# A change to a kernel

A Trainium2 kernel in raw Bass. Each change is traced through the code before it is run; then its result is given, and at the end why.

## The inputs

From the reference program:

~~~python
D_MODEL = 1024
BATCH = 1
SEQ = 128
DEPTH = 2
DEC_BATCH = 1
DEC_SEQ = 512
PAST_LEN = 128
GRID_W = 64
D_A = D_MODEL
FOURIER_GROUPS = 4
FOURIER_GROUP_DIM = D_A // FOURIER_GROUPS
D_B = D_MODEL
CONV_K = 3
FC_IN = 2 * D_A + 4 * D_B
SSD_EXPAND = 2
SSD_D_INNER = SSD_EXPAND * D_MODEL
SSD_HEAD_DIM = 64
SSD_HEADS = SSD_D_INNER // SSD_HEAD_DIM
SSD_GROUPS = 8
SSD_D_STATE = 128
SSD_CONV_DIM = SSD_D_INNER + 2 * SSD_GROUPS * SSD_D_STATE
SSD_IN = SSD_D_INNER + SSD_CONV_DIM + 2 * SSD_HEADS
CHUNK = 128
EPS = 1e-6
kernel_name = "hybrid_fourier_shortconv_ssd_diffusion_step"
_drawn_inputs = setup_inputs
def setup_inputs(seed: int = 0) -> dict:
    key = jax.random.key(seed)
    ks = jax.random.split(key, 24)
    nrm = lambda k, shape, s: jax.random.normal(k, shape, jnp.float32) * s
    ne = (DEPTH + 1) // 2
    no = DEPTH // 2
    dt0 = jnp.exp(jax.random.uniform(ks[14], (no, 2, SSD_HEADS), jnp.float32,
                                     minval=math.log(1e-3), maxval=math.log(1e-1)))
    return {
        "x_prompt": nrm(ks[0], (BATCH, SEQ, D_MODEL), 1.0),
        "x_sample": nrm(ks[1], (DEC_BATCH, DEC_SEQ, D_MODEL), 1.0),
        "state_ssm": nrm(ks[2], (DEC_BATCH, no, 2, SSD_HEADS, SSD_HEAD_DIM, SSD_D_STATE), 0.3),
        "c": nrm(ks[3], (DEC_BATCH, D_MODEL), 1.0),
        "c_ctx": nrm(ks[4], (D_MODEL,), 1.0),
        "w_mod": nrm(ks[5], (DEPTH, D_MODEL, 3 * D_MODEL), D_MODEL ** -0.5),
        "b_mod": nrm(ks[6], (DEPTH, 3 * D_MODEL), 0.02),
        "norm_g": 1.0 + nrm(ks[7], (DEPTH, D_MODEL), 0.02),
        "fc_w_in": nrm(ks[8], (ne, D_MODEL, FC_IN), D_MODEL ** -0.5),
        "fc_conv_w": nrm(ks[9], (ne, CONV_K, D_B), CONV_K ** -0.5),
        "fc_w_out": nrm(ks[10], (ne, D_A + D_B, D_MODEL), (D_A + D_B) ** -0.5),
        "ssd_w_in": nrm(ks[11], (no, D_MODEL, SSD_IN), D_MODEL ** -0.5),
        "ssd_conv_w": nrm(ks[12], (no, CONV_K, SSD_CONV_DIM), CONV_K ** -0.5),
        "ssd_conv_b": nrm(ks[13], (no, SSD_CONV_DIM), 0.02),
        "ssd_dt_bias": dt0 + jnp.log(-jnp.expm1(-dt0)),
        "ssd_a_log": jnp.log(jax.random.uniform(ks[15], (no, 2, SSD_HEADS), jnp.float32, minval=1.0, maxval=16.0)),
        "ssd_d": 1.0 + nrm(ks[16], (no, SSD_HEADS), 0.1),
        "ssd_norm_g": 1.0 + nrm(ks[17], (no, SSD_D_INNER), 0.02),
        "ssd_w_out": nrm(ks[18], (no, SSD_D_INNER, D_MODEL), SSD_D_INNER ** -0.5),
        "final_norm_g": 1.0 + nrm(ks[19], (D_MODEL,), 0.02),
    }
def setup_inputs(seed=0):
    import zlib
    import numpy as np
    out = dict(_drawn_inputs(seed))
    spreads = {}
    factors = {'ssd_d': 4.353, 'ssd_norm_g': 6.856, 'final_norm_g': 2.801}
    for name, (base, spread) in spreads.items():
        noise = np.random.default_rng([zlib.crc32(name.encode()), seed]).standard_normal(out[name].shape)
        drawn = base * np.exp(spread * noise) if base else spread * noise
        out[name] = jnp.asarray(drawn.astype(out[name].dtype))
    for name, factor in factors.items():
        out[name] = (out[name] * factor).astype(out[name].dtype)
    return out
~~~

## The kernel

This version passes the check below. Parts that the changes do not touch are left out, as marked.

~~~python
from contextlib import ExitStack
import concourse.bass as bass
from concourse import mybir
F32 = mybir.dt.float32
F32R = mybir.dt.float32r
ALU = mybir.AluOpType
ACT = mybir.ActivationFunctionType
P = 128
D = 1024
KT = D // P
LAT, CTX = 512, 128
TOK = LAT + CTX
# ... lines 13 to 23 left out
G = 8
# ... lines 25 to 30 left out
class Chain:
    def __init__(self, eng, sem, base=0):
        self.eng, self.sem, self.base, self.n = eng, sem, base, 0
    def tick(self, ins):
        self.n += 1
        ins.then_inc(self.sem, 1)
    def sync(self):
        self.eng.wait_ge(self.sem, self.base + self.n)
def build_step(nc, A, outs):
    y_prompt, y_sample, new_state = outs
    mod_scr = nc.dram_tensor("mod_scr", (4, 2, D), F32, kind="Internal").ap()
    x1_scr = nc.dram_tensor("x1_scr", (P, NT * D), F32, kind="Internal").ap()
    l_scr = nc.dram_tensor("l_scr", (64, TOK), F32, kind="Internal").ap()
# ... lines 44 to 46 left out
    wm_src = [A["w_mod"][l].rearrange("(p t) n -> p t n", t=KT) for l in range(2)]
    wout_src = [A[n][0].rearrange("(k p) n -> p k n", p=P) for n in ("fc_w_out", "ssd_w_out")]
    ctx = ExitStack()
    with ctx:
        def sb(name, shape, dt=F32):
            return ctx.enter_context(nc.sbuf_tensor(name, shape, dt))
        def sem(name):
            return ctx.enter_context(nc.semaphore(name))
        PS = ctx.enter_context(nc.psum_tensor("PS", [P, 8, 512], F32))
# ... lines 56 to 59 left out
        h_hi = sb("h_hi", [P, KT, TOK], F32R)
        h_lo = sb("h_lo", [P, KT, TOK], F32R)
# ... lines 62 to 65 left out
        group_sum = cst[:, 3 * P:3 * P + 2]
        ones = sb("ones", [P, P])
        cond = sb("cond", [P, 2, KT])
        par1 = sb("par1", [P, P])
        par2 = sb("par2", [P, 72])
        ss_mod = sb("ss_mod", [P, 2, 2, KT])
# ... lines 72 to 77 left out
        def carve(off, *dims):
            n = 1
            for d in dims:
                n *= d
            assert off + n <= NBIG, (off, dims)
            v = big[:, off:off + n]
            if len(dims) == 2:
                return v.rearrange("p (a b) -> p a b", a=dims[0])
            if len(dims) == 3:
                return v.rearrange("p (a b c) -> p a b c", a=dims[0], b=dims[1])
            if len(dims) == 4:
                return v.rearrange("p (a b c d) -> p a b c d", a=dims[0], b=dims[1], c=dims[2])
            return v
        x = carve(0, NT, D)
        yT = carve(5120, 16, TOK)
# ... lines 93 to 99 stand in the diff
        mod_sb = carve(25220, 2, 512)
        praw = carve(21504 + 2048, 2, P)
        praw3 = carve(23808, P)
# ... lines 103 to 116 left out
        bias_rows = carve(20480, D)
        xn1 = carve(5120, 2, D)
        xT1 = carve(5120 + 2048, KT, TOK)
        gtmp = carve(25100, 2, 512)
        fin_g = carve(17408, D)
        sq_junk = carve(15360, 2, D)
        dtw_raw = carve(24000, KT, 64)
# ... lines 124 to 154 left out
        GT = take(G, GTW)
        CPG = take(G, 16)
# ... lines 157 to 164 left out
        d_in = carve(12400 + 4416, HEADS)
        landed = [sem(f"landed{i}") for i in range(RING)]
        hi_ready, lo_ready, unit_used = sem("hi_ready"), sem("lo_ready"), sem("unit_used")
# ... lines 168 to 174 stand in the diff
        cond_ready, ones_ready, par_T, par_ready = sem("cond_ready"), sem("ones_ready"), sem("par_T"), sem("par_ready")
        sq_done, ms_done, rstd_done, xn_done = sem("sq_done"), sem("ms_done"), sem("rstd_done"), sem("xn_done")
        xt_ready, xt_done, v_done, hh_done, h_ready = sem("xt_ready"), sem("xt_done"), sem("v_done"), sem("hh_done"), sem("h_ready")
        h_odd_ready = sem("h_odd_ready")
        xtb_done = sem("xtb_done")
        fdone, ub_ready, gd_ready, q_ready, ab_act, ab_dve = sem("fdone"), sem("ub_ready"), sem("gd_ready"), sem("q_ready"), sem("ab_act"), sem("ab_dve")
        ld_ready, ya_done, dft_landed = sem("ld_ready"), sem("ya_done"), sem("dft_landed")
        conv_step, yb_done = sem("conv_step"), sem("yb_done")
        modw_landed, acc_step, red_ready, row_copied, row_stored, bias_landed = (
            sem("modw_landed"), sem("acc_step"), sem("red_ready"), sem("row_copied"), sem("row_stored"), sem("bias_landed"))
        bias_zeroed = sem("bias_zeroed")
        x_back, gate_landed = sem("x_back"), sem("gate_landed")
        yh_done, yl_done, y_even_used = sem("yh_done"), sem("yl_done"), sem("y_even_used")
        out_ready, out_evac, x_updated = sem("out_ready"), sem("out_evac"), sem("x_updated")
        p3_landed, stored = sem("p3_landed"), sem("stored")
        mod_step = sem("mod_step")
        exponent_ready = sem("exponent_ready")
        w_done, w_full = sem("w_done"), sem("w_full")
        cpg_ready, cp0_ready, dt_rows = sem("cpg_ready"), sem("cp0_ready"), sem("dt_rows")
        (dtw_landed, tot_copied, bc_landed, dtw_hi, dtw_lo, dtp_ready, cum_ready, lt_ready, tab_dve, tab_act, tables_ready) = (sem(n) for n in (
            "dtw_landed", "tot_copied", "bc_landed", "dtw_hi", "dtw_lo", "dtp_ready", "cum_ready", "lt_ready", "tab_dve", "tab_act", "tables_ready"))
        (proj_free, z_ready, zth_done, cen_done, tap_step, th_done, conv_done, grp_done) = (sem(n) for n in (
            "proj_free", "z_ready", "zth_done", "cen_done", "tap_step", "th_done", "conv_done", "grp_done"))
        (tr_ready, tok_done, h0_landed, h_T, hs0_done, cb_ready, cbm_done, xw_done, st_ready, st_done, hd_done) = (sem(n) for n in (
            "tr_ready", "tok_done", "h0_landed", "h_T", "hs0_done", "cb_ready", "cbm_done", "xw_done", "st_ready", "st_done", "hd_done"))
        (sc_ready, sc_done, small_stored, m_done, exp_done, g_done, y_ready, t_done, pool_step, u_done, a_step, gz_done) = (sem(n) for n in (
            "sc_ready", "sc_done", "small_stored", "m_done", "exp_done", "g_done", "y_ready", "t_done", "pool_step", "u_done", "a_step", "gz_done"))
        (sqy_done, msy_done, ry_done, yn_done, ytr_ready, yt_done, fg_landed, fin_done) = (sem(n) for n in (
            "sqy_done", "msy_done", "ry_done", "yn_done", "ytr_ready", "yt_done", "fg_landed", "fin_done"))
        y_stored = [sem(f"y_stored{i}") for i in range(2)]
        lfb_landed = [sem(f"lfb_landed{i}") for i in range(2)]
        block = ctx.enter_context(nc.Block())
        def split_hi(act, u, slot):
            act.wait_ge(landed[slot], 16 * (u // RING + 1) if isinstance(u, int) else u[1])
            un = u if isinstance(u, int) else u[0]
            if not isinstance(u, int) or u >= RING:
                act.wait_ge(unit_used, un - (RING - 1))
            act.activation(w_hi[:, slot, :], raw_w[:, slot, :], ACT.Copy).then_inc(hi_ready, 1)
        def split_lo(dve, u, slot):
            un = u if isinstance(u, int) else u[0]
            dve.wait_ge(hi_ready, un + 1)
            dve.tensor_tensor(w_lo[:, slot, :], raw_w[:, slot, :], w_hi[:, slot, :].bitcast(F32),
                              ALU.subtract).then_inc(lo_ready, 1)
# ... lines 218 to 226 left out
        def h_wait(eng, layer, kt):
            eng.wait_ge(h_odd_ready if kt % 2 else h_ready, KT // 2 * layer + kt // 2 + 1)
        def channel_tile(pe, slot, pair):
            for kt in range(KT):
                ws = slice(kt * P, (kt + 1) * P)
                for n, (w, h) in enumerate(((w_hi, h_hi), (w_hi, h_lo), (w_lo, h_hi))):
                    for s in range(2):
                        mm = pe.matmul(PS[:, 2 * pair + s, 0:HALF], w[:, slot, ws], h[:, kt, s * HALF:(s + 1) * HALF],
                                       start=(kt == 0 and n == 0), stop=(kt == KT - 1 and n == 2))
            mm.then_inc(unit_used, 1)
        def norm_act(act):
            junk = carve(20480, D)
            for t in range(NT + 2):
                if t < NT:
                    act.wait_ge(x_landed[t], 16)
                    if t:
                        act.wait_ge(sq_done, t)
                    act.activation(junk, x[:, t, :], ACT.Square, accum_out=ssq[:, t:t + 1]).then_inc(sq_done, 1)
                if t >= 2:
                    act.wait_ge(xt_ready, t - 1)
                    b = 2 * (t % 2)
                    act.activation(xT0[:, :, (t - 2) * P:(t - 1) * P],
                                   PS[:, b:b + 2, :].rearrange("p b (k n) -> p (b k) n", n=P),
                                   ACT.Copy).then_inc(xt_done, 1)
        def norm_pool(pool, layer):
            for t in range(NT):
                n = NT * layer + t
                pool.wait_ge(sq_done, n + 1)
                pool.tensor_scalar(rstd[:, n:n + 1], ssq[:, n:n + 1], 1.0 / D, EPS, ALU.mult, ALU.add).then_inc(ms_done, 1)
                pool.wait_ge(ms_done, n + 1)
                pool.tensor_tensor(rstd[:, n:n + 1], rstd[:, n:n + 1], half_neg[:, :], ALU.pow).then_inc(rstd_done, 1)
        def norm_dve_tile(dve, layer, xnb, t):
            n = NT * layer + t
            dve.wait_ge(rstd_done, n + 1)
            if t >= 2:
                dve.wait_ge(xt_ready, n - 1)
            dve.tensor_scalar(xnb[:, t % 2, :], x[:, t, :], rstd[:, n:n + 1], None, ALU.mult).then_inc(xn_done, 1)
        def norm_pe_tile(pe, t):
            pe.wait_ge(xn_done, t + 1)
            if t >= 2:
                pe.wait_ge(xt_done, t - 1)
            b = 2 * (t % 2)
            for k in range(KT):
# ... lines 270 to 295 stand in the diff
                pool.tensor_tensor(h_lo[:, k, :], xT0[:, k, :], h_hi[:, k, :].bitcast(F32), ALU.subtract).then_inc(h_odd_ready, 1)
        def h_act(act, k):
            act.wait_ge(v_done, 2 * (k + 1))
            act.activation(h_hi[:, k, :], xT0[:, k, :], ACT.Copy).then_inc(hh_done, 1)
# ... lines 300 to 316 left out
        def out_split_dst(layer, q):
            if q in RING_STEPS[layer]:
                return y_hi[:, q % 2, :], y_lo[:, q % 2, :]
            return h_hi[:, q - 8, :], h_lo[:, q - 8, :]
# ... lines 321 to 332 left out
        def y_split_act(act, layer, q):
# ... lines 334 to 338 left out
            act.activation(out_split_dst(layer, q)[0], out_src(layer, q), ACT.Copy).then_inc(yh_done, 1)
        def y_split_dve(dve, layer, q):
            dve.wait_ge(yh_done, SPLIT_BASE[layer] + SPLITS[layer].index(q) + 1)
            hi, lo = out_split_dst(layer, q)
            dve.tensor_tensor(lo, out_src(layer, q), hi.bitcast(F32), ALU.subtract).then_inc(yl_done, 1)
# ... lines 344 to 354 left out
        def residual(dve, layer, hh, t):
# ... lines 356 to 366 left out
            dve.tensor_tensor(gtmp[:, t % 2, :], PS[:, (5 * hh + t) % 8, :], gate[:, int(t == NT - 1), 512 * hh:512 * hh + 512],
                              ALU.mult).then_inc(out_evac, 1)
            dve.wait_ge(out_evac, 10 * layer + 5 * hh + t + 1)
            xs = x[:, t, 512 * hh:512 * hh + 512]
            dve.tensor_tensor(xs, xs, gtmp[:, t % 2, :], ALU.add).then_inc(x_updated, 1)
# ... lines 372 to 398 left out
        def out_pe(pe, layer):
            u0 = (OUT0, OUT1)[layer]
            steps = list(range(24)) if layer == 0 else list(range(16)) + list(range(24, 32))
            for q in steps:
                hh, kt = q // 16, q % 16
                first, last = ((0, 15), (0, 15) if layer == 0 else (8, 7))[hh]
                if layer == 0 and q == 20:
                    pe.wait_ge(p3_landed, 16)
                    pe.wait_ge(out_evac, 4)
                    pe.transpose(PS[:, 3, 0:32], praw3[0:32, :], ident[0:32, 0:32]).then_inc(mod_T, 1)
# ... lines 409 to 453 left out
        def tile_square_act(act, t):
            junk = carve(17408, D)
# ... lines 456 to 458 left out
        def tile_mod_act(act, t):
# ... lines 460 to 462 left out
            for k in range(4):
                e = act.activation(xT1[:, k, t * P:(t + 1) * P], PS[:, TPAIR[t], k * P:(k + 1) * P], ACT.Identity,
                                   bias=ss_mod[:, 0, c, k:k + 1], scale=ss_mod[:, 1, c, k:k + 1])
            e.then_inc(xt_done, 1)
        def tile_hi_act(act, t):
            act.wait_ge(xt_done, NT + t + 1)
            act.wait_ge(xtb_done, t + 1)
            act.activation(h_hi[:, :, t * P:(t + 1) * P], xT1[:, :, t * P:(t + 1) * P], ACT.Copy).then_inc(hh_done, 1)
        def tile_mod_dve(dve, t):
# ... lines 472 to 474 left out
            for k in range(4, KT):
                e = dve.tensor_scalar(xT1[:, k, t * P:(t + 1) * P], PS[:, TPAIR[t] + 1, (k - 4) * P:(k - 3) * P],
                                      ss_mod[:, 1, c, k:k + 1], ss_mod[:, 0, c, k:k + 1], ALU.mult, ALU.add)
            e.then_inc(xtb_done, 1)
        def tile_lo(eng, t, k0, done):
            eng.wait_ge(hh_done, KT + t + 1)
            ks, ts = slice(k0, k0 + 4), slice(t * P, (t + 1) * P)
            eng.tensor_tensor(h_lo[:, ks, ts], xT1[:, ks, ts], h_hi[:, ks, ts].bitcast(F32), ALU.subtract).then_inc(done, 1)
        def tile_wait(pe, t):
            pe.wait_ge(h_ready, KT // 2 + t + 1)
            pe.wait_ge(h_odd_ready, KT // 2 + t + 1)
        def tail_act(act):
# ... lines 487 to 496 left out
            out_next_unit(act, split_hi, OUT0 + 12)
            tile_mod_act(act, 3)
            out_next_unit(act, split_hi, OUT0 + 13)
            tile_square_act(act, 4)
            tile_hi_act(act, 3)
            tile_mod_act(act, 4)
            tile_hi_act(act, 4)
# ... lines 504 to 510 stand in the diff
            residual(dve, 0, 1, 0)
            norm_dve_tile(dve, 1, xn1, 0)
            residual(dve, 0, 1, 1)
            tile_mod_dve(dve, 0)
            norm_dve_tile(dve, 1, xn1, 1)
            tile_lo(dve, 0, 0, h_ready)
            residual(dve, 0, 1, 2)
            tile_mod_dve(dve, 1)
            norm_dve_tile(dve, 1, xn1, 2)
            tile_lo(dve, 1, 0, h_ready)
            residual(dve, 0, 1, 3)
            tile_mod_dve(dve, 2)
            norm_dve_tile(dve, 1, xn1, 3)
            tile_lo(dve, 2, 0, h_ready)
            out_next_unit(dve, split_lo, OUT0 + 12)
            residual(dve, 0, 1, 4)
            tile_mod_dve(dve, 3)
            out_next_unit(dve, split_lo, OUT0 + 13)
            norm_dve_tile(dve, 1, xn1, 4)
            tile_lo(dve, 3, 0, h_ready)
            conv_params_dve(dve)
            tile_mod_dve(dve, 4)
            tile_lo(dve, 4, 0, h_ready)
            out_next_unit(dve, split_lo, OUT0 + 14)
            out_next_unit(dve, split_lo, OUT0 + 15)
        def tail_pool(pool):
            for t in range(NT):
                n = NT + t
                pool.wait_ge(sq_done, n + 1)
                pool.tensor_scalar(rstd[:, n:n + 1], ssq[:, n:n + 1], 1.0 / D, EPS, ALU.mult, ALU.add).then_inc(ms_done, 1)
# ... lines 541 to 545 left out
        def early_sp(sp, j):
            if j == 4:
# ... lines 548 to 552 left out
                sp.wait_ge(cb_ready, 2 * G)
                sp.wait_ge(tr_ready, 5 * G)
                sp.wait_ge(conv_done, 4 * G)
# ... lines 556 to 562 left out
            sp.dma_start(h_lo[:, 2 * j:2 * j + 2, :].bitcast(F32), y_scr[:, 2 * j:2 * j + 2, :]).then_inc(y_back[j], 16)
        def early_act(act, k):
            act.wait_ge(y_back[k // 2], 16)
            act.activation(h_hi[:, k, :], h_lo[:, k, :].bitcast(F32), ACT.Copy).then_inc(eh_done, 1)
        def early_dve(dve, k):
            dve.wait_ge(eh_done, k + 1)
            dve.tensor_tensor(h_lo[:, k, :], h_lo[:, k, :].bitcast(F32), h_hi[:, k, :].bitcast(F32), ALU.subtract).then_inc(el_done, 1)
        def early_pe(pe, k):
            if k == 0:
                pe.wait_ge(proj_free, 9 * G)
            if k % 2 == 0:
                pe.wait_ge(lo_ready, OUT1 + k // 2 + 1)
            pe.wait_ge(el_done, k + 1)
            for t in range(4):
                out_tile(pe, 1, k, t)
        y_back = [sem(f"y_back{i}") for i in range(8)]
# ... lines 579 to 610 stand in the diff
                for n, (w, h) in enumerate(((w_hi, h_hi), (w_hi, h_lo), (w_lo, h_hi))):
# ... lines 612 to 618 stand in the diff
            for t in range(3):
                norm_pe_tile(pe, t)
            pe.wait_ge(par_landed, 16 * PAR_DMAS)
            pe.transpose(PS[:, 6, 0:P], praw[:, 0, :], ident)
            pe.transpose(PS[:, 6, P:P + 72], praw[0:72, 1, :], ident[0:72, 0:72]).then_inc(par_T, 1)
            for t in range(3, NT):
                norm_pe_tile(pe, t)
            pe.wait_ge(cond_padded, 1)
# ... lines 627 to 640 stand in the diff
                pe.wait_ge(act_freed, 4 * i + k - 1)
                channel_tile(pe, k, k % 2)
            pe.wait_ge(ub_ready, 2 * i + 2)
# ... lines 644 to 648 left out
            for b, src in enumerate((2, 3, 0, 1, None)):
                if b == 4:
                    pe.wait_ge(q_ready, i + 1)
                for kt in range(2):
                    lhs = ut[:, kt, LAT:TOK] if src is None else ub[:, kt, src * P:(src + 1) * P]
# ... lines 654 to 665 left out
        def fourier_act(act, i, first):
            for k in range(4):
                act.wait_ge(unit_used, 4 * i + k + 1)
                src = pair_view(2 if first and k == 2 else k % 2)
                if k < 2:
                    if not first:
                        act.wait_ge(gd_ready, 5 * i)
                    act.activation(halves(ut[:, k, :]), src, ACT.Copy).then_inc(act_freed, 1)
                else:
                    if not first:
                        act.wait_ge(ya_done, 2 * i)
                    act.activation(halves(sz_a[:, k - 2, :]), src, ACT.Silu).then_inc(act_freed, 1)
                split_hi(act, unit(RING, i, 4, k), k)
# ... lines 679 to 681 left out
            act.activation(d02_sb, PS[:, 4, 0:2 * HG], ACT.Copy).then_inc(q_ready, 1)
            if not first:
                act.wait_ge(ld_ready, 2 * i)
            for b, r in ((2, 0), (3, 2), (4, 4)):
                act.wait_ge(gd_ready, 5 * i + b + 1)
                both = PS[:, 4 + b % 4, 0:2 * HG].rearrange("p (c m) -> p c m", c=2)
                act.activation(ab[:, r, 0:2, :], both[:, :, 0:P], ACT.Copy)
                act.activation(ab[:, r, 2:4, :], both[:, :, P:0:-1], ACT.Copy).then_inc(ab_act, 1)
        def fourier_dve(dve, i, first):
            ch = Chain(dve, fdone, 4 * i)
            for k in range(4):
                if k < 2:
# ... lines 694 to 703 left out
                    dve.tensor_tensor(ub[:, k, 0:P], e01[:, k, 0:P], e01[:, k, P:256], ALU.add).then_inc(ub_ready, 1)
# ... lines 705 to 722 left out
            for kt in range(2):
# ... lines 724 to 729 left out
                dve.tensor_tensor(yt[:, 0, LAT:TOK], PS[:, (6, 4)[kt], 0:P], sz_a[:, kt, LAT:TOK], ALU.mult).then_inc(ya_done, 1)
# ... lines 731 to 754 left out
        def mod_pool(pool):
# ... lines 756 to 764 left out
            for n in range(16):
                chunk, tp = n // 4, n % 4
                if n == 0:
                    pool.wait_ge(h_ready, KT // 2)
                    pool.wait_ge(h_odd_ready, KT // 2)
                else:
                    pool.wait_ge(acc_step, 4 * n)
                src = wm_src[0][:, :, 2048:3072] if chunk == 0 else wm_src[1][:, :, 1024 * (chunk - 1):1024 * chunk]
                pool.dma_start(mod_w, src[:, 2 * tp:2 * tp + 2, :]).then_inc(modw_landed, 16)
# ... lines 774 to 791 left out
        def conv_act(act, i, first, last):
            for p in range(8):
                act.wait_ge(unit_used, C0 + 8 * i + p + 1)
                src = pair_view(p % 2)
                j = p % 2
                if p < 2:
# ... lines 798 to 801 left out
                    act.activation(halves(cv_c[:, j, :]), src, ACT.Copy).then_inc(act_freed, 1)
                if p == 3:
# ... lines 804 to 806 left out
                    act.activation(mod_row, PS[:, 4, :], ACT.Copy).then_inc(row_copied, 1)
                if p >= 6:
                    if not first:
                        act.wait_ge(yb_done, 2 * i)
                    act.activation(halves(sz_b[:, j, :]), src, ACT.Silu).then_inc(act_freed, 1)
                split_hi(act, unit(C0 + RING, i, 8, p), p % 4)
        def conv_dve(dve, i, first, last):
            ch = Chain(dve, conv_step, CONV_DVE * i)
            for p in range(8):
                j = p % 2
                src = pair_view(p % 2)
# ... lines 818 to 868 left out
        def lfb_load(sp, g, c, slot):
            src = l_scr.rearrange("(g r) t -> g r t", r=8)[bass.ds(g, 1), :, c * P:(c + 1) * P]
# ... lines 871 to 888 left out
        def dt_weights_act(act):
            act.wait_ge(unit_used, OUT0 + 12)
            act.wait_ge(dtw_landed, 16)
            src = dtw_raw.rearrange("p k (d g h) -> p k d g h", d=2, g=G)
# ... lines 893 to 900 left out
        def conv_params_dve(dve):
# ... lines 902 to 904 left out
            for i in range(4):
                src = p1[:, :, i:16:2] if i < 2 else p1[:, :, 16 + 8 * (i - 2):24 + 8 * (i - 2)]
# ... lines 907 to 1104 left out
        class Body:
            def __init__(self, i, par, ssd=True, proj=True):
                self.i, self.par, self.ssd, self.proj = i, par, ssd, proj
                self.g = 2 * i + par
                self.n = self.g + 1
                self.np = (par + 1) % 2
                self.static = isinstance(i, int)
            def steps(self, engine):
                for step in PROLOGUE if not self.ssd else BODY[engine] if self.proj else LAST[engine]:
                    name = step.rstrip("0123456789")
                    yield name, [int(d) for d in step[len(name):]]
            def unit(self, k):
                return 12 * self.i + (IN1 + 6 * (self.par + 1) + k), (6 * (self.par + 1) + k) % RING
            def split_unit(self, k):
                c = IN1 + 6 * (self.par + 1) + k + 4
                if self.static:
                    return c + 12 * self.i
                return (12 * self.i + c, 48 * self.i + 16 * (c // RING + 1))
            def count2(self, c):
                m = 5 * self.par + c
                return 5 * self.i + m // 2, m % 2
        def ssd_pe(pe, B):
            g, n = B.g, B.n
            b0 = 5 * g
            for ev, a in B.steps("PE"):
# ... lines 1130 to 1149 left out
                elif ev == "Z":
                    t, half = a
# ... lines 1152 to 1226 left out
        def ssd_act(act, B):
# ... lines 1228 to 1235 left out
            for ev, a in B.steps("ACT"):
# ... lines 1237 to 1244 left out
                src = pair_view(pair)
# ... lines 1246 to 1301 left out
        def ssd_dve(dve, B):
# ... lines 1303 to 1311 left out
            for ev, a in B.steps("DVE"):
# ... lines 1313 to 1321 left out
                if ev == "tap":
                    cpn = cp[:, B.np, :]
                    cv_ = cvx[:, k, :] if k < 3 else cvC[:, B.np, :]
                    src = pair_view(pair)
# ... lines 1326 to 1338 left out
                elif ev == "sz":
# ... lines 1340 to 1343 left out
                    dve.scalar_tensor_tensor(out=sz[:, k, :], in0=zth[:, k % 2, :], scalar=1.0, in1=zs,
                                             op0=ALU.add, op1=ALU.mult).then_inc(proj_free, 1)
# ... lines 1346 to 1356 left out
                elif ev == "cbm":
                    dve.wait_ge(cb_ready, 2 * g + k + 1)
                    m, src = (4, PS[:, 7, :].rearrange("p (c l) -> p c l", c=4)) if k == 0 else (1, PS[:, 5, 0:P].unsqueeze(1))
# ... lines 1360 to 1362 left out
                elif ev == "G":
# ... lines 1364 to 1372 left out
                    dve.tensor_tensor(gm[:, r, :, :], ea[:, r, :, :], wt[:, r, :, :], ALU.mult).then_inc(g_done, 1)
                elif ev == "hup":
                    dve.wait_ge(st_ready, 3 * g + k + 1)
                    dve.wait_ge(hd_done, 3 * g + k + 1)
                    dve.tensor_tensor(hs[:, k + 1, :], PS[:, (4, 5, 4)[k], :], hd, ALU.add).then_inc(st_done, 1)
                elif ev == "yt":
# ... lines 1379 to 1381 left out
                    dve.tensor_tensor(yo.rearrange("p (h q) -> p h q", h=8), PS[:, (6, 4)[k % 2], :].rearrange("p (h q) -> p h q", h=8),
                                      heads(EL, 8, k), ALU.mult).then_inc(t_done, 1)
                elif ev == "ya":
# ... lines 1385 to 1388 left out
                    dve.tensor_tensor(aa[:, r, :], PS[:, (7, 5)[k % 2], 0:256], uu[:, r, :], ALU.add).then_inc(a_step, 1)
                    dve.wait_ge(a_step, b0 + k + 1)
                    dve.tensor_tensor(aa[:, r, :], aa[:, r, :], sz[:, k, :], ALU.mult).then_inc(gz_done, 1)
        def ssd_pool(pool, B):
# ... lines 1393 to 1405 left out
            for ev, a in B.steps("Pool"):
# ... lines 1407 to 1414 left out
                elif ev == "W":
# ... lines 1416 to 1418 left out
                    pool.tensor_tensor(wt[:, r, :, :], cbm[:, 1, k, :].unsqueeze(1).to_broadcast([P, 4, P]),
                                       table(tab, DTO + 4, 4)[:, k, :].unsqueeze(2).to_broadcast([P, 4, P]), ALU.mult).then_inc(w_done, 1)
# ... lines 1421 to 1427 left out
                elif ev == "u":
# ... lines 1429 to 1435 left out
                    else:
# ... lines 1437 to 1439 left out
                        pool.tensor_tensor(uu[:, r, :], uu[:, r, :], yo[:, 0:256], ALU.add).then_inc(u_done, 1)
                elif ev == "rs":
                    pool.wait_ge(sqy_done, b0 + k + 1)
                    pool.tensor_tensor(ry[:, r:r + 1], ssy[:, r:r + 1], eps_col[:, :], ALU.add).then_inc(msy_done, 1)
# ... lines 1444 to 1451 left out
        def ssd_sp(sp, B):
            g, n = B.g, B.n
            b0 = 5 * g
            for ev, a in B.steps("SP"):
# ... lines 1456 to 1462 left out
                if ev == "ld":
                    u, slot = B.unit(k)
                    sp.wait_ge(lo_ready, u + 3)
                    if B.static and n + 1 >= G:
# ... lines 1467 to 1469 left out
                elif ev == "lfb":
                    if B.static and g == G - 1 and k >= 3:
# ... lines 1472 to 1475 left out
                elif ev == "nst":
# ... lines 1477 to 1479 left out
                    if not (B.static and g + 1 == G):
# ... lines 1481 to 1487 left out
        def all_groups(eng, part):
            part(eng, Body(-1, 1, ssd=False))
            with eng.Fori(0, 3) as i:
                part(eng, Body(i, 0))
                part(eng, Body(i, 1))
            part(eng, Body(3, 0))
            part(eng, Body(3, 1, proj=False))
        PAR_DMAS = 6
        def fc_col(u):
            if u < 16:
                i, k = u // 4, u % 4
                return (0, 0, D, D)[k] + P * (2 * i + k % 2)
            i, p = (u - 16) // 8, (u - 16) % 8
            return (3 * D, 4 * D, 2 * D, 5 * D)[p // 2] + P * (2 * i + p % 2)
# ... lines 1502 to 1507 left out
        def _(sp):
# ... lines 1509 to 1512 left out
            sp.dma_start(praw[96:128, 0, :], A["ssd_conv_b"].rearrange("a (t n) -> (a t) n", n=P)).then_inc(par_landed, 16)
            sp.dma_start(praw[0:16, 1, :], A["norm_g"].rearrange("a (t n) -> (a t) n", n=P)).then_inc(par_landed, 16)
            sp.dma_start(praw[16:40, 1, :], A["fc_conv_w"].rearrange("a k (t n) -> (a k t) n", n=P)).then_inc(par_landed, 16)
# ... lines 1516 to 1536 stand in the diff
                for k in range(4):
                    sp.wait_ge(lo_ready, 4 * i + k + 1)
                    sp.dma_start(raw_w[:, k, :], fc_src[:, :, fc_col(4 * i + 4 + k):fc_col(4 * i + 4 + k) + P]).then_inc(landed[k], 16)
            for k in range(4):
                sp.wait_ge(lo_ready, 12 + k + 1)
                sp.dma_start(raw_w[:, k, :], fc_src[:, :, fc_col(16 + k):fc_col(16 + k) + P]).then_inc(landed[k], 16)
            for i in range(4):
                for p in range(8):
                    u = C0 + 8 * i + p + 4
                    sp.wait_ge(lo_ready, u - 3)
                    if u < OUT0:
                        src = fc_src[:, :, fc_col(u):fc_col(u) + P]
                        sp.dma_start(raw_w[:, u % 4, :], src).then_inc(landed[u % 4], 16)
# ... lines 1550 to 1570 left out
            sp.dma_start(x1_scr[:, 0:4 * D], x[:, 0:4, :].rearrange("p t d -> p (t d)")).then_inc(y_stored[0], 16)
            sp.dma_start(x1_scr[:, 4 * D:5 * D], x[:, 4, :]).then_inc(y_stored[1], 16)
# ... lines 1573 to 1575 left out
            all_groups(sp, ssd_sp)
            sp.wait_ge(y_ready, 5 * G)
            sp.wait_ge(u_done, 5 * G)
# ... lines 1579 to 1581 left out
            sp.wait_ge(yt_done, 1 + 5 * G)
# ... lines 1583 to 1585 left out
            for v in range(8, N_OUT):
                sp.wait_ge(lo_ready, OUT1 + v - 3)
                out_load(sp, 1, v)
                if v == 9:
                    sp.wait_ge(yl_done, SPLIT_BASE[1] + 4)
                    sp.wait_ge(small_stored, 16 + 32 * G)
                    sp.dma_start(x[:, 0:4, :], x1_scr[:, 0:4 * D].rearrange("p (t d) -> p t d", d=D)).then_inc(x_back, 16)
                    sp.dma_start(x[:, 4, :], x1_scr[:, 4 * D:5 * D]).then_inc(x_back, 16)
# ... lines 1594 to 1605 left out
        def _(pe):
# ... lines 1607 to 1611 left out
            with pe.Fori(1, 4) as i:
                conv_pe(pe, i, False, False)
            pe.wait_ge(act_freed, 31)
# ... lines 1615 to 1621 stand in the diff
        def _(act):
# ... lines 1623 to 1641 stand in the diff
                fourier_act(act, i, False)
            conv_act(act, 0, True, False)
            for q in range(2):
                y_split_act(act, 0, q)
# ... lines 1646 to 1650 left out
            all_groups(act, ssd_act)
# ... lines 1652 to 1654 left out
                if t >= 2:
                    act.wait_ge(sq_done, 10 + t - 1)
                act.activation(sq_junk[:, t % 2, :], x[:, t, :], ACT.Square, accum_out=ssq[:, 10 + t:11 + t]).then_inc(sq_done, 1)
# ... lines 1658 to 1682 stand in the diff
                fourier_dve(dve, i, False)
            conv_dve(dve, 0, True, False)
            for q in range(2):
# ... lines 1686 to 1692 left out
            all_groups(dve, ssd_dve)
            out_dve(dve, 1)
            dve.wait_ge(fg_landed, 16)
            for t in range(NT + 1):
                if t < NT:
                    residual(dve, 1, 1, t)
                if t >= 1:
                    dve.wait_ge(rstd_done, 10 + t)
                    dve.scalar_tensor_tensor(out=x[:, t - 1, :], in0=x[:, t - 1, :], scalar=rstd[:, 9 + t:10 + t], in1=fin_g,
                                             op0=ALU.mult, op1=ALU.mult).then_inc(fin_done, 1)
        @block.gpsimd
        def _(pool):
            pool.memset(condp, 0.0).then_inc(pad_zeroed, 1)
# ... lines 1706 to 1718 left out
            all_groups(pool, ssd_pool)
            norm_pool(pool, 2)
def constants():
# ... lines 1722 to 1728 left out
    half = np.arange(P + 1)
    sin_half = np.sin(th)[:, half]
    sin_half[:, [0, P]] = 0
    grp = np.concatenate([np.cos(th)[:, half], sin_half], 1) / 16
# ... lines 1733 to 1760 left out
~~~

## The check

Each version is built for the chip and then run in the instruction-level simulator with its race detector on. The run must end, and the outputs must be finite and agree with the reference within bounds. A version can fail by a data race, a semaphore race, a deadlock, NaN or inf, wrong values, a read of memory that it has not written, or a refusal by the build. The simulator fills memory that was never written with NaN and refuses most reads of bytes that still belong to an earlier tile. The race detector takes semaphore waits and drains, with what follows from them, as order. Queue order serves between TensorE's matmuls and transposes, except in the row-tile case below; on another engine it does not order a compute instruction's write after an earlier compute instruction's read, whatever the distance. It also counts as data races, when nothing orders them, two engines on one PSUM bank and 32-partition quadrant, reads included; two matmuls from different row tiles of one tiling mode into one bank and quadrant; and two Pool instructions in which different Q7 cores both read or both write the same 16 partitions, the cores being counted from each operand's start partition. A wait on an engine's compute instruction covers its earlier compute instructions. Most reads of SBUF or PSUM bytes last written under another tensor's name are refused, padding included.

## Change 1, to the kernel above

~~~diff
--- before.py
+++ after.py
@@ -93,7 +93,7 @@
         mod_w = carve(15360, 2, D)
         acc = carve(17408, 2, D)
         gate = carve(19456, 2, D)
-        wm = [carve(5120 + 4096 * n, 2, KT, 256) for n in range(2)]
+        wm = carve(5120, KT, 2, 512)
         condp = carve(21504, KT, 32)
         xn = carve(5120 + 8192, 2, D)
         xT0 = carve(15360, KT, TOK)
@@ -168,7 +168,7 @@
         act_freed, dve_freed = sem("act_freed"), sem("dve_freed")
         cond_landed, par_landed = sem("cond_landed"), sem("par_landed")
         x_landed = [sem(f"x_landed{i}") for i in range(NT)]
-        wm_landed = [sem(f"wm_landed{i}") for i in range(2)]
+        wm_landed = [sem(f"wm_landed{i}") for i in range(4)]
         cst_landed, pad_zeroed, cond_padded, ss_step, ss_ready = (
             sem("cst_landed"), sem("pad_zeroed"), sem("cond_padded"), sem("ss_step"), sem("ss_ready"))
         wm_used, mod_copied, mod_T, mod_ready = sem("wm_used"), sem("mod_copied"), sem("mod_T"), sem("mod_ready")
@@ -270,26 +270,27 @@
                 mm = pe.transpose(PS[:, b + k // 4, (k % 4) * P:(k % 4 + 1) * P], xn[:, t % 2, k * P:(k + 1) * P], ident)
             mm.then_inc(xt_ready, 1)
         def ss_dve(dve, c):
-            ks = slice(2 * c, 2 * c + 2)
-            sel = PS[:, 7, 8 * c:8 * c + 8].rearrange("p (s k c) -> p s c k", s=2, c=2)
+            ks = slice(4 * c, 4 * c + 4)
+            sel = PS[:, 6, 0:16].rearrange("p (s k c) -> p s c k", s=2, c=2)
             dve.wait_ge(mod_T, c + 1)
             bias = par2[:, 56:72].rearrange("p (s k) -> p s k", s=2)[:, :, ks]
             for s in range(2):
-                e = dve.tensor_tensor(ss_mod[:, s, :, ks], sel[:, s], bias[:, s].unsqueeze(1).to_broadcast([P, 2, 2]), ALU.add)
+                e = dve.tensor_tensor(ss_mod[:, s, :, ks], sel[:, s], bias[:, s].unsqueeze(1).to_broadcast([P, 2, 4]), ALU.add)
             e.then_inc(ss_step, 1)
             dve.wait_ge(ss_step, c + 1)
             dve.scalar_tensor_tensor(out=ss_mod[:, 1, :, ks], in0=ss_mod[:, 1, :, ks], scalar=1.0,
-                                     in1=par2[:, ks].unsqueeze(1).to_broadcast([P, 2, 2]), op0=ALU.add, op1=ALU.mult).then_inc(ss_ready, 1)
+                                     in1=par2[:, ks].unsqueeze(1).to_broadcast([P, 2, 4]), op0=ALU.add, op1=ALU.mult).then_inc(ss_ready, 1)
         def h_dve(dve, c):
             dve.wait_ge(ss_ready, c + 1)
             if c == 0:
                 dve.wait_ge(xt_done, NT)
-            for k in (2 * c, 2 * c + 1):
+            for k in range(4 * c, 4 * c + 4):
                 for seg, (a, b) in enumerate(SEGS):
                     dve.tensor_scalar(xT0[:, k, a:b], xT0[:, k, a:b], ss_mod[:, 1, seg, k:k + 1], ss_mod[:, 0, seg, k:k + 1],
                                       ALU.mult, ALU.add).then_inc(v_done, 1)
-            dve.wait_ge(hh_done, 2 * c + 1)
-            dve.tensor_tensor(h_lo[:, 2 * c, :], xT0[:, 2 * c, :], h_hi[:, 2 * c, :].bitcast(F32), ALU.subtract).then_inc(h_ready, 1)
+                if k % 2:
+                    dve.wait_ge(hh_done, k)
+                    dve.tensor_tensor(h_lo[:, k - 1, :], xT0[:, k - 1, :], h_hi[:, k - 1, :].bitcast(F32), ALU.subtract).then_inc(h_ready, 1)
         def h_pool(pool):
             for k in range(1, KT, 2):
                 pool.wait_ge(hh_done, k + 1)
@@ -504,7 +505,7 @@
             out_next_unit(act, split_hi, OUT0 + 14)
             out_next_unit(act, split_hi, OUT0 + 15)
         def tail_dve(dve):
-            dve.wait_ge(mod_T, 5)
+            dve.wait_ge(mod_T, 3)
             dve.tensor_copy(ss_mod[:, 0], PS[:, 3, 0:16].rearrange("p (c j) -> p c j", c=2)).then_inc(mod_ready, 1)
             dve.scalar_tensor_tensor(out=ss_mod[:, 1], in0=PS[:, 3, 16:32].rearrange("p (c j) -> p c j", c=2), scalar=1.0,
                                      in1=par2[:, 8:16].unsqueeze(1).to_broadcast([P, 2, KT]), op0=ALU.add, op1=ALU.mult).then_inc(mod_ready, 1)
@@ -579,32 +580,27 @@
         ye = [cvx[:, 0, :], cvx[:, 1, :], cvx[:, 2, :], th]
         eh_done, el_done = sem("eh_done"), sem("el_done")
         def mod_pe(pe, c):
-            pe.wait_ge(wm_landed[c % 2], 32 * (c // 2) + 32)
-            if c:
-                pe.wait_ge(mod_copied, c)
             for half in range(2):
-                for q in range(4):
-                    t = 4 * half + q
-                    mm = pe.matmul(PS[32 * q:32 * q + 32, 6, :].rearrange("p (s n) -> p s n", s=2), condp[:, t, :], wm[c % 2][:, :, t, :],
-                                   start=(half == 0), stop=(half == 1))
+                pe.wait_ge(wm_landed[2 * c + half], 64)
+                for s in range(2):
+                    for q in range(4):
+                        t = 4 * half + q
+                        mm = pe.matmul(PS[32 * q:32 * q + 32, 6 + s, :], condp[:, t, :], wm[:, t, s, :],
+                                       start=(half == 0), stop=(half == 1))
             mm.then_inc(wm_used, 1)
         def mod_T_pe(pe, c):
             pe.wait_ge(mod_copied, c + 1)
-            if c:
-                pe.wait_ge(ss_step, c)
-            for j in range(4):
-                mm = pe.matmul(PS[:, 7, 8 * c + 2 * j:8 * c + 2 * j + 2], mod_sb[:, c % 2, j * P:(j + 1) * P], group_sum,
+            for j in range(8):
+                mm = pe.matmul(PS[:, 6, 2 * j:2 * j + 2], mod_sb[:, j // 4, (j % 4) * P:(j % 4 + 1) * P], group_sum,
                                start=True, stop=True)
             mm.then_inc(mod_T, 1)
         def mod_copy_act(act, c):
             act.wait_ge(wm_used, c + 1)
-            if c >= 2:
-                act.wait_ge(mod_T, c - 1)
-            act.activation(mod_sb[:, c % 2, :], PS[:, 6, :], ACT.Copy).then_inc(mod_copied, 1)
-        def unit_part_pe(pe, u, c):
-            if c == 0:
+            act.activation(mod_sb, PS[:, 6:8, :], ACT.Copy).then_inc(mod_copied, 1)
+        def unit_part_pe(pe, u, kts):
+            if kts[0] == 0:
                 pe.wait_ge(lo_ready, u + 1)
-            for kt in (2 * c, 2 * c + 1):
+            for kt in kts:
                 if u == 0:
                     h_wait(pe, 0, kt)
                 ws = slice(kt * P, (kt + 1) * P)
@@ -612,7 +608,7 @@
                     for s in range(2):
                         mm = pe.matmul(PS[:, 2 * u + s, 0:HALF], w[:, u, ws], h[:, kt, s * HALF:(s + 1) * HALF],
                                        start=(kt == 0 and n == 0), stop=(kt == KT - 1 and n == 2))
-            if c == 3:
+            if kts[-1] == KT - 1:
                 mm.then_inc(unit_used, 1)
         def start_pe(pe):
             pe.wait_ge(cst_landed, 16)
@@ -627,14 +623,14 @@
             pe.wait_ge(par_ready, 2)
             mod_pe(pe, 0)
             mod_T_pe(pe, 0)
-            for c in range(4):
-                if c < 3:
-                    mod_pe(pe, c + 1)
-                unit_part_pe(pe, 0, c)
-                if c < 3:
-                    mod_T_pe(pe, c + 1)
-                unit_part_pe(pe, 1, c)
-                unit_part_pe(pe, 2, c)
+            unit_part_pe(pe, 0, range(0, 4))
+            pe.wait_ge(ss_step, 1)
+            mod_pe(pe, 1)
+            unit_part_pe(pe, 1, range(0, 2))
+            mod_T_pe(pe, 1)
+            unit_part_pe(pe, 1, range(2, 4))
+            for u, kts in ((2, range(0, 4)), (0, range(4, 8)), (1, range(4, 8)), (2, range(4, 8))):
+                unit_part_pe(pe, u, kts)
         def fourier_pe(pe, i, first):
             for k in range(3 if first else 0, 4):
                 pe.wait_ge(lo_ready, 4 * i + k + 1)
@@ -1516,21 +1512,19 @@
             sp.dma_start(praw[40:56, 1, :], A["ssd_norm_g"].rearrange("a (t n) -> (a t) n", n=P)).then_inc(par_landed, 16)
             sp.dma_start(praw[56:72, 1, :], A["b_mod"].rearrange("a (t n) -> (a t) n", n=P)[0:16, :]).then_inc(par_landed, 16)
             def chunk_load(c):
-                if c >= 2:
-                    sp.wait_ge(wm_used, c - 1)
-                for s in range(2):
-                    sp.dma_start(wm[c % 2][:, s], wm_src[0][:, :, 1024 * s + 256 * c:1024 * s + 256 * c + 256]).then_inc(wm_landed[c % 2], 16)
+                for t in range(KT):
+                    src = wm_src[0][:, t, 0:2 * D].rearrange("p (s n) -> p s n", s=2)[:, :, 512 * c:512 * c + 512]
+                    sp.dma_start(wm[:, t], src).then_inc(wm_landed[2 * c + t // 4], 16)
             def first_load(u):
                 sp.dma_start(raw_w[:, u, :], fc_src[:, :, fc_col(u):fc_col(u) + P]).then_inc(landed[u], 16)
             chunk_load(0)
             first_load(0)
             first_load(1)
+            first_load(2)
+            sp.wait_ge(wm_used, 1)
             chunk_load(1)
-            first_load(2)
-            chunk_load(2)
-            chunk_load(3)
             first_load(3)
-            sp.wait_ge(wm_used, 4)
+            sp.wait_ge(wm_used, 2)
             sp.dma_start(dft_g, A["dft_group"]).then_inc(dft_landed, 16)
             sp.dma_start(dft_l, A["dft_token"]).then_inc(dft_landed, 16)
             for i in (0, 1, 2):
@@ -1615,7 +1609,9 @@
             pe.wait_ge(dve_freed, 16)
             out_pe(pe, 0)
             first_units_pe(pe)
-            all_groups(pe, ssd_pe)
+            ssd_pe(pe, Body(-1, 1, ssd=False))
+            for g in range(G):
+                ssd_pe(pe, Body(g // 2, g % 2, proj=g < G - 1))
             pe.wait_ge(yt_done, 1 + 5 * G)
             out_pe(pe, 1)
         @block.scalar
@@ -1623,19 +1619,18 @@
             act.dma_start(cst[:, :], A["consts"]).then_inc(cst_landed, 16)
             act.dma_start(cond[:, 0, :], A["c"].rearrange("a (p t) -> (a p) t", t=KT)).then_inc(cond_landed, 16)
             act.dma_start(cond[:, 1, :], A["c_ctx"].rearrange("(p t) -> p t", t=KT)).then_inc(cond_landed, 16)
+            norm_act(act)
             act.wait_ge(cond_landed, 32)
             act.activation(cond[:, :, :], cond[:, :, :], ACT.Silu).then_inc(cond_ready, 1)
-            norm_act(act)
+            split_hi(act, 0, 0)
             mod_copy_act(act, 0)
-            split_hi(act, 0, 0)
             split_hi(act, 1, 1)
-            for c in range(4):
-                h_act(act, 2 * c)
-                if c < 3:
-                    mod_copy_act(act, c + 1)
-                h_act(act, 2 * c + 1)
-                if c == 0:
-                    split_hi(act, 2, 2)
+            for k in range(4):
+                h_act(act, k)
+            split_hi(act, 2, 2)
+            mod_copy_act(act, 1)
+            for k in range(4, KT):
+                h_act(act, k)
             split_hi(act, 3, 3)
             fourier_act(act, 0, True)
             with act.Fori(1, 4) as i:
@@ -1658,25 +1653,23 @@
         @block.vector
         def _(dve):
             dve.memset(ones[:, :], 1.0).then_inc(ones_ready, 1)
-            for t in range(3):
+            for t in range(4):
                 norm_dve_tile(dve, 0, xn, t)
+            dve.wait_ge(par_T, 1)
+            dve.tensor_scalar(par1[:, :], PS[:, 6, 0:P], 0.5, None, ALU.mult).then_inc(par_ready, 1)
+            dve.tensor_copy(par2[:, :], PS[:, 6, P:P + 72]).then_inc(par_ready, 1)
+            norm_dve_tile(dve, 0, xn, 4)
             dve.wait_ge(pad_zeroed, 1)
             dve.wait_ge(cond_ready, 1)
             dve.tensor_copy(condp.rearrange("p t c -> p c t")[:, 0:2, :], cond[:, :, :]).then_inc(cond_padded, 1)
-            norm_dve_tile(dve, 0, xn, 3)
-            dve.wait_ge(par_T, 1)
-            dve.tensor_scalar(par1[:, :], PS[:, 6, 0:P], 0.5, None, ALU.mult).then_inc(par_ready, 1)
-            dve.tensor_copy(par2[:, :], PS[:, 6, P:P + 72]).then_inc(par_ready, 1)
+            split_lo(dve, 0, 0)
             dve.wait_ge(par_ready, 2)
-            norm_dve_tile(dve, 0, xn, 4)
-            split_lo(dve, 0, 0)
             ss_dve(dve, 0)
+            split_lo(dve, 1, 1)
             h_dve(dve, 0)
-            split_lo(dve, 1, 1)
             split_lo(dve, 2, 2)
-            for c in range(1, 4):
-                ss_dve(dve, c)
-                h_dve(dve, c)
+            ss_dve(dve, 1)
+            h_dve(dve, 1)
             split_lo(dve, 3, 3)
             fourier_dve(dve, 0, True)
             with dve.Fori(1, 4) as i:
~~~

### Trace

1. Hunks, in order.
- `wm` becomes one `carve(5120, KT, 2, 512)`.
- `wm_landed` goes from 2 to 4 semaphores.
- `ss_dve` works on four k per call, reading PS bank 6 columns 0:16. `h_dve` handles four k per call.
- `tail_dve` waits `mod_T` 3 instead of 5.
- `mod_pe` writes banks 6 and 7. `mod_T_pe` makes eight matmuls into bank 6. `mod_copy_act` copies both banks. `unit_part_pe` takes a kt range.
- `start_pe` has a new order.
- SP loads two chunks of eight DMAs. Its gates are `wm_used` 1 and 2.
- PE unrolls the SSD groups in Python.
- ACT and DVE start sequences are reordered.

2. Space. Old `wm` was 2 x 2·8·256 = 8192 elements, 5120..13312. The new one is 8·2·512 = 8192, the same range. `xn` starts at 13312 and `xT0` at 15360, so nothing new is overlapped. `mod_sb` is unchanged at 25220..26244.

3. Loads. `wm_src[0][:, t, 0:2 * D]` viewed as (s n), sliced 512c..512c+512, gives [128, 2, 512], matching `wm[:, t]`. For c=0, t=0..3 increments `wm_landed[0]` to 64 and t=4..7 `wm_landed[1]` to 64. For c=1 the indices are 2 and 3. `mod_pe` waits 64 on `2 * c + half` and then reads t=4·half+q. Only the full sum of each group is waited for, so the Trainium skill's warning about a shared DMA semaphore (intermediate values do not tell which transfer landed) does not bite.

4. Can chunk 1 overwrite chunk 0 early? SP waits `wm_used` 1, carried by the last matmul of `mod_pe(0)`. It covers the earlier ones. `dft_g` and `dft_l` wait for 2, the new total. Does this gate imply less than the old value 4? Old `mod_pe(3)` was issued after `unit_part_pe(pe, 0, 1)`, hence after kt 0..3 of h. New `mod_pe(1)` follows unit 0 on kt 0..3 as well. For h, the implied history is the same.

5. PSUM in `mod_pe`. Each output is 32 partitions x 512 fp32, exactly one bank. For each bank 6+s and quadrant q there is one start (half 0) and one accumulate (half 1). The Trainium skill's PSUM page says a first matmul clears only its bank and the quadrants written, so groups for other q or s survive. All contract over 128 partitions, so no second row tile appears.

6. Bank 6 ownership. The parameter transposes go there. DVE reads them into `par1` and `par2`, each incrementing `par_ready`, and PE keeps `pe.wait_ge(par_ready, 2)` before `mod_pe(0)`. ACT copies banks 6:8 after `wm_used` 1. `mod_T_pe(0)` writes bank 6 after `mod_copied` 1. DVE reads after `mod_T` 1. The old `ss_step` wait left `mod_T_pe`: does `mod_pe(1)` write bank 6 under DVE's read? `pe.wait_ge(ss_step, 1)` stands before it, and the increment is on the second of the two reading instructions. For c=1, `mod_T_pe(1)` waits `mod_copied` 2. The last bank-6 read precedes DVE's `h_dve(1)`, whose `h_ready` PE waits for at unit 0 kt 4, before any Fourier matmul.

7. `mod_sb` is now single. ACT's second copy waits `wm_used` 2; that matmul follows the `mod_T_pe(0)` matmuls on PE, so the reads are covered. `mod_copied` 1, waited by PE, also orders the two ACT writes. The two-bank ACT read of [128, 2, 512] matches `mod_sb`; the Trainium skill's advanced page says one instruction may read several banks.

8. Indexing. j = 4s + kk reads `mod_sb[:, s, kk*128...]` and writes columns 2j, 2j+1, the layout (s k c) with k=4. Feature tile is 4c+kk, equal to `ks = slice(4 * c, 4 * c + 4)`. Shapes: `sel[:, s]` [P,2,4], bias [P,2,4], `ss_mod[:, s, :, ks]` [P,2,4]. Bias rows 56:72 are s-major with eight k each. Right values. All sixteen columns are written before the read.

9. `h_dve`, c=0. k=0: v_done 2. k=1: v_done 4, then wait `hh_done` 1 (`h_act(0)`), `h_lo[0]`, h_ready 1. k=3: wait `hh_done` 3 covers `h_act(2)`, h_ready 2. c=1: k=5 gives 3, and k=7 waits 7 and gives 4. Pool's odd tiles wait k+1. `h_wait` counts agree. The `xT0` writes wait `xt_done` 5 once.

10. PE units. Unit 0 waits lo_ready 1, unit 1 lo_ready 2 at `range(0, 2)`, unit 2 lo_ready 3. Does unit 1 or 2 read h without a wait? Unit 0 has waited for kt 0..3 earlier on the same engine, and for 4..7 before the second halves. Banks are 0,1 / 2,3 / 4,5, each with one start at kt 0. `unit_used` fires at kt 7 in order 0, 1, 2.

11. Deadlock, first phase. ACT's `norm_act` ends on `xt_ready` 5, which needs DVE tile 4. That tile is issued before DVE's `cond_ready` wait, so moving Silu after `norm_act` closes no cycle. DVE tile 3 needs `xt_ready` 2; `par_T` needs PE tiles 0..2; tile 4 needs `xt_ready` 3, already issued. PE tiles 3 and 4 come before `cond_padded`. Then Silu, `condp`, `split_hi(0)`, `mod_pe(0)`, copy, `mod_T` 1, `ss_dve(0)`.

12. Second phase. ACT `split_hi(1)` comes after copy 0, and DVE `split_lo(1)` after `ss_dve(0)`. `h_dve(0)` and `h_act(0..3)` interlock forward. Unit 0 runs kt 0..3, then `mod_pe(1)` with `wm_landed[2]`, `[3]`, loaded after `wm_used` 1. ACT `split_hi(2)` needs only `landed[2]`, loaded before SP's wait. Copy 1 needs `wm_used` 2. `mod_T` 2 frees `ss_dve(1)`; `split_lo(2)` is ahead of it and waits for nothing later. `first_load(3)` follows chunk 1. No cycle.

13. Counters elsewhere. Start now gives `mod_T` 2, and the q=20 transpose makes 3, matching `tail_dve` (old 4+1=5). Could an omitted line wait on `mod_T`, `mod_copied` or `wm_used` with an old count? Lines 541 to 545 and 902 to 904 are left out; no printed one does.

14. PE unrolled. Old order: Body(-1,1), (0,0),(0,1)...(2,1), (3,0), (3,1,proj=False). New: g=0..7 gives the same pairs, with `proj` False only at g=7. `unit` and `count2` are linear in i and accept ints. Only `B.static` changes for i<3; lines 1130 to 1149 and 1152 to 1226 of `ssd_pe` are left out, but the printed uses in SP also test `n + 1 >= G` or g = G-1, false for small i. Other engines keep their own loops, tied only by counts.

15. New same-engine neighbours. DVE tile 4 overwrites `xn[:, 0]` after `xt_ready` 3, so PE's read is done. `ss_mod` in place waits `ss_step`; `h_dve` waits `ss_ready`. `split_hi` calls stay in order 0..3, so `hi_ready` counts hold. Later Fourier ACT writes wait `unit_used`, issued after all `wm` and `mod_sb` reads.

16. Weighing. No printed line gives a fault. The riskiest new access is `mod_pe(1)` writing banks 6 and 7 after the shared use of bank 6, closed by `pe.wait_ge(ss_step, 1)`. The remaining doubt lies in omitted waits and the static path of `ssd_pe`. Forecast: the version passes.

Verdict before the run: it passes the check (chance of passing: 88 in 100).

### Result

The version passed the check. It also gave the right result on a Trainium2 chip.

## Why change 1 passed

A near version deadlocked:

~~~text
DeadlockException: Deadlock detected!
simulate(): machine quiescent with 54 timeline(s) still parked — deadlock:
  core 0 I-10128: parked on SemWait { wait: SyncWait { sync_type: semaphore, id: 133, ant_name: Some("sq_done"), wait_mode: sem_ge_imm, wait_value: Some(6), wait_reg: None }, receive_overhead_ns: 35 }
  core 0 I-228: parked on SemWait { wait: SyncWait { sync_type: semaphore, id: 169, ant_name: Some("x_updated"), wait_mode: sem_ge_imm, wait_value: Some(10), wait_reg: None }, receive_overhead_ns: 0 }
[cut]
~~~

From that version to this one:

~~~diff
--- before.py
+++ after.py
@@ -506,5 +506,5 @@
             out_next_unit(act, split_hi, OUT0 + 15)
         def tail_dve(dve):
-            dve.wait_ge(mod_T, 5)
+            dve.wait_ge(mod_T, 3)
             dve.tensor_copy(ss_mod[:, 0], PS[:, 3, 0:16].rearrange("p (c j) -> p c j", c=2)).then_inc(mod_ready, 1)
             dve.scalar_tensor_tensor(out=ss_mod[:, 1], in0=PS[:, 3, 16:32].rearrange("p (c j) -> p c j", c=2), scalar=1.0,
~~~

The count that could most easily have broken is `mod_T`, because its producers shrank. Before the change `mod_T_pe` ran for chunks 0 to 3 and gave 4. The change calls it only as `mod_T_pe(pe, 0)` and `mod_T_pe(pe, 1)`, each ending in one `mm.then_inc(mod_T, 1)`, so it gives 2. In `out_pe` the transpose of `praw3` at `q == 20` adds 1. The total at the head of `tail_dve` is therefore 3, and the passing version waits `dve.wait_ge(mod_T, 3)`.

The near version kept `dve.wait_ge(mod_T, 5)`. No printed increment takes the count past 3, so DVE stops before `residual(dve, 0, 1, 0)`. By then `x_updated` has had at most its five increments from the first half of layer 0, and the second five never come, which fits the park on `x_updated` at 10. No square of the second norm can follow, so `sq_done` stays at the 5 of the first norm, which fits the park on `sq_done` at 6. The printed part of the message does not show the `mod_T` wait itself. Since that constant is the only line that differs, it is the cause.

The rule comes from the code: a threshold on a cumulative semaphore must lie above the count before the increment that is waited for and no higher than its producers can reach, here 3: 2 from the start and 1 from the transpose.

The trace in hindsight. The forecast was right. Step 13 decided it: two increments from the start plus the transpose make 3, against the old 4 + 1 = 5. Recounted, that holds, and the near version confirms that 5 is never reached. The bank-6 ordering in step 6, by `pe.wait_ge(ss_step, 1)`, and the half-by-half counts in step 9 also agree with the code. Step 13 (other waits on `mod_T`, `mod_copied` or `wm_used`) and step 14 (the static path of `ssd_pe`) rested partly on left-out lines. The pass settles both doubts for the simulator, and the right result on the chip agrees with it. Step 16 ranked the reuse of bank 6 as the riskiest place; no run shown removes its wait.

To carry over. When a change merges chunks so that a cumulative semaphore gets fewer increments, recount every later wait on it, in other phases too, including increments added by unrelated producers.
